# A change to a kernel

A Trainium2 kernel in Tile for eight cores. Each change is traced through the code before it is run; then its result is given, and at the end why.

## The inputs

From the reference program:

~~~python
D_MODEL = 1024
BATCH = 1
SEQ = 512
DEPTH = 1
N_META = 16
BLOCK = 128
N_PAD = BLOCK - N_META
EPS = 1e-6
N_BRANCH = 4
SB_DIM = 64
SB_HEADS = D_MODEL // 128
SB_W = SB_HEADS * SB_DIM
RET_QK = 64
RET_V = 128
RET_HEADS = D_MODEL // 256
RET_QK_W = RET_HEADS * RET_QK
RET_V_W = RET_HEADS * RET_V
RW_DIM = 64
RW_HEADS = D_MODEL // 128
RW_W = RW_HEADS * RW_DIM
RW_W_LORA = 64
RW_A_LORA = 64
RW_V_LORA = 32
RW_G_LORA = 128
RW_IN = 3 * RW_W + RW_W_LORA + RW_A_LORA + RW_G_LORA
RW_LN_EPS = 64e-5
SW_DIM = 64
SW_QH = D_MODEL // 128
SW_KVH = SW_QH // 4
SW_G = SW_QH // SW_KVH
SW_Q_W = SW_QH * SW_DIM
SW_KV_W = SW_KVH * SW_DIM
WINDOW = 128
D_FF = 4 * D_MODEL
IN_SIZES = (SB_W, SB_W, SB_W,
            RET_QK_W, RET_QK_W, RET_V_W, RET_V_W,
            RW_IN,
            SW_Q_W, SW_KV_W, SW_KV_W,
            N_BRANCH * D_MODEL)
N_IN = 3 * SB_W + 2 * RET_QK_W + 2 * RET_V_W + RW_IN + SW_Q_W + 2 * SW_KV_W + N_BRANCH * D_MODEL
~~~

The reference program's inputs, by name, type and shape, before any split over the cores:

~~~text
x: bfloat16 [1, 512, 1024]
meta: bfloat16 [16, 1024]
norm1_g: bfloat16 [1, 1024]
w_in: bfloat16 [1, 1024, 9728]
rw_mu: bfloat16 [1, 1792]
rw_w0: bfloat16 [1, 512]
rw_w2: bfloat16 [1, 64, 512]
rw_a0: bfloat16 [1, 512]
rw_a2: bfloat16 [1, 64, 512]
rw_g2: bfloat16 [1, 128, 512]
rw_kk: bfloat16 [1, 512]
rw_ka: bfloat16 [1, 512]
rw_rk: bfloat16 [1, 8, 64]
rw_ln_g: bfloat16 [1, 512]
rw_ln_b: bfloat16 [1, 512]
rw_v0: bfloat16 [0, 512]
rw_v1: bfloat16 [0, 1024, 32]
rw_v2: bfloat16 [0, 32, 512]
sw_qn_g: bfloat16 [1, 64]
sw_kn_g: bfloat16 [1, 64]
sw_sink: bfloat16 [1, 8]
p_sb: bfloat16 [1, 512, 1024]
p_ret: bfloat16 [1, 512, 1024]
p_rw: bfloat16 [1, 512, 1024]
p_sw: bfloat16 [1, 512, 1024]
w_o: bfloat16 [1, 1024, 1024]
norm2_g: bfloat16 [1, 1024]
w_up: bfloat16 [1, 1024, 4096]
w_down: bfloat16 [1, 4096, 1024]
~~~

## The kernel

This version passes the check below.

~~~python
from contextlib import contextmanager
import numpy as np
import ml_dtypes
import concourse.bass as bass
import concourse.tile as tile
from concourse import mybir
BF = mybir.dt.bfloat16
F32 = mybir.dt.float32
U16 = mybir.dt.uint16
A = mybir.AluOpType
AF = mybir.ActivationFunctionType
AX = mybir.AxisListType
ALL8 = ("core_a", "core_b", "hbm")
GROUPS = [list(range(8))]
C0 = -0.5 * float(np.exp(-0.5))
NEG = -1.0e30
def input_shard_spec():
    last = (None, None, ALL8)
    vec = (None, ALL8)
    return {
        "rw_w0": vec, "rw_a0": vec, "rw_kk": vec, "rw_ka": vec, "rw_ln_g": vec, "rw_ln_b": vec,
        "rw_w2": last, "rw_a2": last, "rw_g2": last, "rw_rk": (None, ALL8, None),
        "sw_sink": vec,
        "p_sb": last, "p_ret": last, "p_rw": last, "p_sw": last,
        "w_up": last, "w_down": last,
    }
def _tables():
    bf = ml_dtypes.bfloat16
    s = np.arange(128)[:, None]
    t = np.arange(128)[None, :]
    ident = np.eye(128, dtype=np.float32)
    strict = (s < t).astype(np.float32)
    incl = (s <= t).astype(np.float32)
    cb = np.concatenate([ident, -strict, incl, strict, incl], axis=1).astype(bf)
    lev = []
    for l in range(7):
        b = 1 << l
        same = (s // (2 * b)) == (t // (2 * b))
        lev.append((same & (s % (2 * b) < b) & (t % (2 * b) >= b)))
    cm = np.zeros((128, 7, 2, 64), np.uint16)
    for l in range(7):
        b = 1 << l
        hi = (np.arange(128) // b) % 2 == 1
        cm[:, l, 0] = lev[l].T[:, ~hi]
        cm[:, l, 1] = lev[l][:, hi]
    cm = cm.reshape(128, -1)
    bias = np.full((8, 128, 384), NEG, np.float32)
    p = np.arange(128)[:, None]
    j = np.arange(128)[None, :]
    for h in range(8):
        sl = 2.0 ** (-8.0 * (h + 1) / 8)
        bias[h, :, 0:128] = np.where(p - j >= 0, -sl * (p - j), NEG)
        bias[h, :, 240:256] = 0.0
        bias[h, :, 256:384] = np.where(p + 128 - j < 128, -sl * (p + 128 - j), NEG)
    tm = np.zeros((128, 2, 129), np.float32)
    tt = np.arange(129)[None, :]
    tm[:, 1] = (s < tt).astype(np.float32) - (s < 64).astype(np.float32)
    tm[:, 0] = tm[:, 1] * (s >= 112)
    dec = np.zeros((8, 2, 528), np.float64)
    i = np.arange(528) - 264
    for c in range(8):
        g = np.log(1.0 - 2.0 ** (-5.0 - (c // 2)))
        dec[c, 0] = np.exp(g * i)
        dec[c, 1] = np.exp(-g * i) * 0.125
    return cb, cm, ident, bias, dec.astype(np.float32), tm.reshape(128, 258)
def build(tc, ins, outs, dbg=None):
    nc = tc.nc
    cb_np, cm_np, id_np, bias_np, dec_np, tm_np = _tables()
    d_cb = nc.inline_tensor(cb_np, name="t_cb")
    d_cm = nc.inline_tensor(cm_np, name="t_cm")
    d_id = nc.inline_tensor(id_np, name="t_id")
    d_bias = nc.inline_tensor(bias_np, name="t_bias")
    d_dec = nc.inline_tensor(dec_np, name="t_dec")
    d_tm = nc.inline_tensor(tm_np, name="t_tm")
    d_cs = nc.inline_tensor(tm_np.sum(0, keepdims=True).astype(ml_dtypes.bfloat16), name="t_cs")
    pid = nc.sync.partition_id()
    with tc.sbuf_pool(name="sb", bufs=1) as P, tc.psum_pool(name="ps", bufs=1) as PP:
        def sb(shape, dt, name, tag=None, bufs=1):
            return P.tile(shape, dt, name=name, tag=tag or name, bufs=bufs)
        cnt = [0]
        def pair(tag="B"):
            return bank(tag=tag + "0"), bank(tag=tag + "1")
        def bank(dt=F32, tag="bank"):
            cnt[0] += 1
            return PP.tile([128, 512] if dt == F32 else [128, 1024], dt, name=f"pk{cnt[0]}", tag=tag, bufs=2 if tag == "bank" else 1)
        turn = [0]
        def any_bank(dt=F32):
            turn[0] += 1
            return bank(dt, ("bank", "mix", "B0", "B1", "bank", "rwk", "A0", "A1")[turn[0] % 8])
        pinned = [False]
        last = [None]
        def behind(ins, prev):
            tc.add_manual_dep(ins.ins, prev.ins.name, mybir.DependencyInfo(mybir.DependencyClass.NoSync, mybir.DependencyReason.DATA), reason="order")
        def pin(ins):
            if pinned[0]:
                if last[0] is not None:
                    behind(ins, last[0])
                last[0] = ins
            return ins
        def mm(out, lhsT, rhs, start=True, stop=True):
            return pin(nc.tensor.matmul(out, lhsT, rhs, start=start, stop=stop))
        def tp(out, in_, idn):
            return pin(nc.tensor.transpose(out, in_, idn))
        @contextmanager
        def later(n=3000):
            was = pinned[0]
            pinned[0] = False
            with tc.high_priority(offset=-n):
                yield
            pinned[0] = was
        dma = nc.sync.dma_start
        onesb = sb([128, 1], BF, "onesb")
        nc.vector.memset(onesb[:], 1.0)
        warm = sb([128, 1], BF, "warm")
        nc.scalar.activation(warm[:], onesb[:], AF.Tanh)
        wz = sb([128, 512], BF, "wz")
        nc.vector.memset(wz[:], 0.0)
        pwz = bank(tag="mix")
        for i in range(18):
            nc.tensor.matmul(pwz[:], wz[:, 0:128], wz[:], start=True, stop=True)
        X = sb([128, 4, 1024], BF, "X")
        FR = sb([128, 4, 1024], BF, "FR")
        XM = sb([128, 1024], BF, "XM")
        nc.vector.memset(XM[:], 0.0)
        xr = ins["x"][0].rearrange("(b p) d -> p b d", p=128)
        g1b = FR[:, 2]
        dma(X[:, 0], xr[:, 0])
        dma(XM[112:128, :], ins["meta"][:, :])
        nc.scalar.dma_start(g1b, ins["norm1_g"][0].partition_broadcast(128))
        dma(X[:, 1], xr[:, 1])
        CB = sb([128, 640], BF, "CB")
        ident = CB[:, 0:128]
        mask4 = CB[:, 128:640]
        nc.scalar.dma_start(ident, d_cb[:, 0:128])
        dma(X[:, 2], xr[:, 2])
        dma(X[:, 3], xr[:, 3])
        wi = ins["w_in"][0].rearrange("(k p) n -> p k n", p=128)
        WZ = sb([128, 8, 640], BF, "WZ")
        WT = sb([128, 8, 512], BF, "WT")
        WG = sb([128, 8, 4, 128], BF, "WG")
        WV2 = sb([128, 8, 64], BF, "WV2")
        def wseg(dst, off):
            dma(dst, wi[:, :, bass.ds(off, dst.shape[-1])])
        PV = sb([128, 16], BF, "PV")
        PL = sb([128, 16], BF, "PL")
        PF = sb([128, 16], F32, "PF")
        nc.vector.memset(PV[:], 0.0)
        nc.vector.memset(PL[:], 0.0)
        mu = ins["rw_mu"][0]
        def pcol(q, t, c, lo, hi, src):
            q(t[lo:hi, c:c + 1], src.unsqueeze(1))
        sd = nc.scalar.dma_start
        gp = nc.gpsimd.dma_start
        W2X = sb([65, 64], BF, "W2X")
        A2X = sb([128, 64], BF, "A2X")
        pcol(gp, PV, 1, 0, 128, mu[1536:1664])
        pcol(gp, PV, 4, 0, 64, ins["rw_a0"][0])
        pcol(gp, PV, 5, 0, 64, ins["rw_kk"][0])
        pcol(gp, PV, 6, 0, 64, ins["rw_ka"][0])
        sd(W2X[0:64, :], ins["rw_w2"][0])
        sd(W2X[64:65, :], ins["rw_w0"][:, :])
        sd(A2X[64:128, :], ins["rw_a2"][0])
        dma(WZ[:, :, 128:384], wi[:, :, 4608:4864])
        pcol(dma, PV, 0, 0, 64, mu[bass.ds(pid * 64, 64)])
        pcol(dma, PV, 0, 64, 128, mu[bass.ds(pid * 64 + 512, 64)])
        wseg(WZ[:, :, 0:64], pid * 64 + 3072)
        wseg(WZ[:, :, 64:128], pid * 64 + 3584)
        TM = sb([128, 2, 129], F32, "TM")
        dma(TM[:], d_tm[:, :].rearrange("p (a t) -> p a t", a=2))
        CSX = sb([65, 2, 129], BF, "CSX")
        dma(CSX[64:65], d_cs[:, :].rearrange("p (a t) -> p a t", a=2))
        dma(mask4, d_cb[:, 128:640])
        wseg(WT[:, :, 448:512], pid * 64 + 4096)
        BR = sb([128, 6, 64], BF, "BR")
        dma(BR[:, 0], mu[bass.ds(pid * 64 + 1024, 64)].partition_broadcast(128))
        CM = sb([128, 7, 2, 64], U16, "CM")
        dma(CM[:], d_cm[:, :].rearrange("p (l a t) -> p l a t", l=7, a=2))
        wseg(WT[:, :, 0:64], pid * 64 + 1024)
        wseg(WT[:, :, 64:128], (pid // 4) * 64 + 5504)
        wseg(WT[:, :, 128:192], pid * 64 + 2048)
        wseg(WT[:, :, 192:256], (pid // 2) * 128 + (1 - pid % 2) * 64 + 2048)
        wseg(WT[:, :, 256:320], pid * 64 + 2560)
        wseg(WT[:, :, 320:384], pid * 64 + 4864)
        wseg(WT[:, :, 384:448], (pid // 4) * 64 + 5376)
        wseg(WZ[:, :, 512:576], pid * 64)
        wseg(WZ[:, :, 576:640], pid * 64 + 512)
        wseg(WZ[:, :, 384:448], (pid // 2) * 64 + 1536)
        wseg(WZ[:, :, 448:512], (pid // 2) * 64 + 1792)
        DEC = sb([128, 528], F32, "DEC")
        for q in range(2):
            dma(DEC[64 * q:64 * q + 64, :], d_dec[bass.ds(pid, 1), q, :][0].partition_broadcast(64))
        SWB = sb([128, 384], F32, "SWB")
        dma(SWB[:], d_bias[bass.ds(pid, 1), :, :][0])
        IDF = sb([128, 128], F32, "IDF")
        dma(IDF[:], d_id[:, :])
        for b in range(4):
            wseg(WG[:, :, b], pid * 128 + 5632 + 1024 * b)
        PW = sb([128, 2, 8, 128], BF, "PW")
        for p0, j0, n in ((0, 0, "p_sb"), (64, 0, "p_ret"), (64, 1, "p_rw"), (0, 1, "p_sw")):
            dma(PW[p0:p0 + 64, j0], ins[n][0].rearrange("(r p) n -> p r n", p=64))
        XO = sb([64, 1024], BF, "XO")
        dma(XO[:], ins["x"][0, bass.ds(pid * 64, 64), :])
        WU = sb([128, 8, 512], BF, "WU")
        dma(WU[:], ins["w_up"][0].rearrange("(k p) n -> p k n", p=128))
        WD = sb([128, 32, 128], BF, "WD")
        dma(WD[:], ins["w_down"][0].rearrange("(k p) n -> p k n", p=128))
        PM = sb([128, 8], F32, "PM")
        mh = sb([128, 16], F32, "mh")
        nc.gpsimd.memset(mh[:], -0.5)
        hT = sb([128, 8, 641], BF, "hT")
        nc.gpsimd.memset(hT[:, :, 0:113], 0.0)
        th = sb([65, 640], BF, "th")
        nc.gpsimd.memset(th[:], 0.0)
        nc.gpsimd.memset(th[64:65, :], 1.0)
        ssx = sb([128, 5], F32, "ssx")
        junk = FR[:, 3]
        rsx = sb([128, 5], F32, "rsx")
        pinned[0] = True
        hc = {}
        pza = zt_ps = None
        hi_ = {}
        def h_stat(c):
            src = XM[:] if c == 0 else X[:, c - 1]
            nc.scalar.activation(junk, src, AF.Square, accum_out=ssx[:, c:c + 1])
            v = nc.vector.tensor_scalar(out=ssx[:, c:c + 1], in0=ssx[:, c:c + 1], scalar1=1.0 / 1024, scalar2=1e-6, op0=A.mult, op1=A.add)
            if c > 1:
                behind(v, hi_[c - 2])
            return nc.gpsimd.tensor_tensor(out=rsx[:, c:c + 1], in0=ssx[:, c:c + 1], in1=mh[:, 0:1], op=A.pow)
        def h_block(c):
            src = XM[:] if c == 0 else X[:, c - 1]
            H = FR[:, c % 2]
            hi_[c] = nc.vector.scalar_tensor_tensor(out=H, in0=src, scalar=rsx[:, c:c + 1], in1=g1b, op0=A.mult, op1=A.mult)
            pt = bank(BF)
            for k in range(8):
                tp(pt[:, k * 128:(k + 1) * 128], H[:, k * 128:(k + 1) * 128], ident)
            pv = pt[:].rearrange("p (k t) -> p k t", k=8)
            if c == 0:
                behind(nc.vector.tensor_copy(hT[:, :, 113:129], pv[:, :, 112:128]), hi_[0])
            else:
                nc.scalar.copy(hT[:, :, 1 + 128 * c:129 + 128 * c], pv)
        def z_block(ps, col, c):
            main, meta = ps
            o = meta[:, 0:16] if c == 0 else main[:, 128 * c - 128:128 * c]
            lo, hi = (113, 129) if c == 0 else (128 * c + 1, 128 * c + 129)
            for k in range(8):
                mm(o, WZ[:, k, col:col + 128], hT[:, k, lo:hi], start=(k == 0), stop=(k == 7))
        pwa = pair("A")
        prk = pair("B")
        h_stat(0)
        for c in range(5):
            if c < 4:
                lastpow = h_stat(c + 1)
            h_block(c)
            if c > 0:
                z_block(pwa, 128, c - 1)
                z_block(prk, 0, c - 1)
        lasth = hi_[4]
        z_block(pwa, 128, 4)
        z_block(prk, 0, 4)
        with tc.issue_after(lastpow.ins):
            pcol(gp, PL, 0, 0, 128, mu[1664:1792])
            pcol(gp, PL, 1, 0, 64, ins["rw_rk"][0, 0])
            gp(BR[:, 1], ins["rw_ln_g"][0].partition_broadcast(128))
            gp(BR[:, 2], ins["rw_ln_b"][0].partition_broadcast(128))
            gp(BR[:, 3], ins["sw_qn_g"][0].partition_broadcast(128))
            gp(BR[:, 4], ins["sw_kn_g"][0].partition_broadcast(128))
            gp(BR[:, 5, 0:1], ins["sw_sink"][0].partition_broadcast(128))
            G2 = sb([128, 64], BF, "G2")
            gp(G2[:], ins["rw_g2"][0])
            N2 = sb([128, 8], BF, "N2")
            gp(N2[:], ins["norm2_g"][0].rearrange("(k p) -> p k", p=128))
            onesf = sb([128, 528], F32, "onesf")
            nc.gpsimd.memset(onesf[:], 1.0)
            KR = sb([64, 5, 2, 128], BF, "KR")
            BK = sb([64, 5, 2, 128], BF, "BK")
            sqk = sb([64, 640], BF, "sqk")
            rkp = sb([64, 640], BF, "rkp")
            for tt in (KR, BK):
                nc.gpsimd.memset(tt[:, 0, :, 0:112], 0.0)
            nc.gpsimd.memset(sqk[:, 0:112], 0.0)
            nc.gpsimd.memset(rkp[:, 0:112], 0.0)
            T = sb([128, 5, 128], BF, "T")
            TT = sb([128, 5, 128], BF, "TT")
            XS = sb([128, 5, 128], BF, "XS")
            nc.gpsimd.memset(XS[:], 0.0)
            for tt in (T, TT):
                nc.gpsimd.tensor_copy(tt[:], ident.unsqueeze(1).to_broadcast([128, 5, 128]))
        def shift_mix(ps, m, m1, out):
            main, meta = ps
            t = sb([128, 528], F32, f"smt{cnt[0]}", "smt", 2)
            nc.scalar.activation(t[:, 0:16], meta[:, 0:16], AF.Identity, scale=m1)
            nc.scalar.activation(t[:, 16:528], main[:], AF.Identity, scale=m1)
            nc.vector.tensor_copy(out[:, 0:1], t[:, 0:1])
            nc.vector.scalar_tensor_tensor(out=out[:, 1:17], in0=meta[:, 0:16], scalar=m, in1=t[:, 1:17], op0=A.mult, op1=A.add)
            nc.vector.scalar_tensor_tensor(out=out[:, 17:528], in0=main[:, 0:511], scalar=m, in1=t[:, 17:528], op0=A.mult, op1=A.add)
        with tc.issue_after(lasth.ins):
            nc.vector.tensor_copy(PF[:], PV[:])
            nc.vector.tensor_scalar(out=PM[:, 0:3], in0=PF[:, 0:3], scalar1=-1.0, scalar2=1.0, op0=A.mult, op1=A.add)
            nc.vector.tensor_scalar(out=PM[:, 3:5], in0=PF[:, 3:5], scalar1=0.5, scalar2=None, op0=A.mult)
            nc.vector.tensor_scalar(out=PM[:, 5:6], in0=PF[:, 6:7], scalar1=0.5, scalar2=None, op0=A.mult)
            nc.vector.tensor_scalar(out=PM[:, 6:7], in0=PF[:, 6:7], scalar1=-0.5, scalar2=1.0, op0=A.mult, op1=A.add)
            wv2f = sb([128, 64], BF, "wv2f")
            WV1 = sb([128, 8, 64], BF, "WV1")
            nc.vector.tensor_scalar(out=wv2f[:], in0=BR[:, 0], scalar1=-1.0, scalar2=1.0, op0=A.mult, op1=A.add)
            nc.vector.tensor_tensor(out=WV2[:], in0=WT[:, :, 448:512], in1=BR[:, 0].unsqueeze(1).to_broadcast([128, 8, 64]), op=A.mult)
            nc.vector.tensor_tensor(out=WV1[:], in0=WT[:, :, 448:512], in1=wv2f[:].unsqueeze(1).to_broadcast([128, 8, 64]), op=A.mult)
        VR = sb([128, 5, 64], BF, "VR")
        V4 = sb([128, 5, 256], BF, "V4")
        QK = sb([128, 5, 128], F32, "QK")
        sbg = sb([128, 4, 64], BF, "sbg")
        tbg = sb([128, 4, 64], F32, "tbg")
        GT = sb([128, 4, 512], BF, "GT")
        YT = sb([128, 2, 512], BF, "YT")
        YP = ((0, 0), (64, 0), (64, 1), (0, 1))
        def flip(src, bidx, tag="mix"):
            pt = bank(BF, tag)
            for i in range(4):
                tp(pt[0:64, i * 128:i * 128 + 128], src[:, i], ident)
            p0, j0 = YP[bidx]
            nc.scalar.copy(YT[p0:p0 + 64, j0], pt[0:64, 0:512])
        def rv():
            pv_ = bank()
            for c in range(5):
                for k in range(8):
                    mm(pv_[:, c * 64:c * 64 + 64], hT[:, k, 1 + c * 128:129 + c * 128], WV1[:, k], start=(k == 0), stop=False)
                    if k % 4 == 3:
                        yield
                for k in range(8):
                    mm(pv_[:, c * 64:c * 64 + 64], hT[:, k, c * 128:128 + c * 128], WV2[:, k], start=False, stop=(k == 7))
                    if k % 4 == 3:
                        yield
            nc.scalar.copy(VR[:], pv_[:, 0:320].rearrange("p (c e) -> p c e", c=5))
        def zt(ps, col):
            main, meta = ps
            for k in range(8):
                mm(meta[:, 0:16], WZ[:, k, col:col + 128], hT[:, k, 113:129], start=(k == 0), stop=(k == 7))
            yield
            for k in range(8):
                mm(main[:], WZ[:, k, col:col + 128], hT[:, k, 129:641], start=(k == 0), stop=(k == 7))
                yield
        def tok(c):
            pw = bank()
            for k in range(8):
                mm(pw[:, 0:448], hT[:, k, 1 + c * 128:129 + c * 128], WT[:, k, 0:448], start=(k == 0), stop=(k == 7))
                yield
            nc.scalar.copy(V4[:, c], pw[:, 0:256])
            nc.scalar.copy(QK[:, c], pw[:, 320:448])
            if c > 0:
                nc.scalar.activation(tbg[:, c - 1], pw[:, 256:320], AF.Tanh, scale=0.5)
                nc.vector.scalar_tensor_tensor(out=sbg[:, c - 1], in0=tbg[:, c - 1], scalar=1.0, in1=pw[:, 256:320], op0=A.add, op1=A.mult)
        def gate(b):
            pz = bank(tag="A" + str(b % 2))
            for k in range(8):
                mm(pz[:], WG[:, k, b], hT[:, k, 129:641], start=(k == 0), stop=(k == 7))
                yield
            nc.scalar.activation(GT[:, b], pz[:], AF.Tanh, scale=0.5)
        cgd = sb([128, 528], BF, "cgd")
        sg = sb([128, 528], BF, "sg")
        PLF = sb([128, 4], F32, "PLF")
        lg = sb([128, 4, 64], F32, "lg")
        qb = sb([128, 4, 64], F32, "qb")
        def rw_gate():
            ps = pair()
            yield from zt(ps, 256)
            with later(500):
                behind(nc.vector.tensor_copy(PLF[:, 0:1], PL[:, 0:1]), mark[0])
                behind(nc.vector.tensor_scalar(out=PLF[:, 1:2], in0=PL[:, 0:1], scalar1=-1.0, scalar2=1.0, op0=A.mult, op1=A.add), mark[0])
                shift_mix(ps, PLF[:, 0:1], PLF[:, 1:2], cgd)
                nc.scalar.activation(cgd[:], cgd[:], AF.Tanh, scale=0.5)
                nc.gpsimd.tensor_scalar(out=sg[:], in0=cgd[:], scalar1=0.5, scalar2=0.5, op0=A.mult, op1=A.add)
                nc.gpsimd.tensor_tensor(out=rkp[:, 112:640], in0=cr, in1=kp[:], op=A.mult)
                pgt = bank(tag="mix")
                for i in range(4):
                    mm(pgt[:, i * 64:i * 64 + 64], sg[:, 16 + i * 128:144 + i * 128], G2[:])
                for c in range(1, 5):
                    mm(pgt[:, 256 + c:257 + c], rkp[:, c * 128:(c + 1) * 128], PL[0:64, 1:2])
                bon = sb([128, 4], F32, "bon")
                nc.vector.tensor_copy(bon[:], pgt[:, 257:261])
                pgv = pgt[:, 0:256].rearrange("p (c e) -> p c e", c=4)
                for i in range(4):
                    nc.vector.scalar_tensor_tensor(out=qb[:, i], in0=VR[:, i + 1], scalar=bon[:, i:i + 1], in1=BR[:, 2], op0=A.mult, op1=A.add)
                nc.vector.tensor_tensor(out=lg[:], in0=pgv, in1=BR[:, 1].unsqueeze(1).to_broadcast([128, 4, 64]), op=A.mult)
                nc.vector.tensor_tensor(out=qb[:], in0=pgv, in1=qb[:], op=A.mult)
        qT = sb([64, 640], BF, "sbq")
        kT = sb([64, 640], BF, "sbk")
        SBT = sb([128, 2, 1281], F32, "SBT")
        Am = [sb([128, 640], BF, f"sba{i}") for i in range(2)]
        AT = [sb([128, 640], BF, f"sbt{i}") for i in range(2)]
        def sb_block(i):
            n = 128 * (i + 1)
            w, s, a, at = SBT[:, i % 2, 0:640], SBT[:, i % 2, 640:1281], Am[i % 2], AT[i % 2]
            if i < 2:
                nc.gpsimd.memset(a[:, 0:112], 0.0)
            ps, pm = pair()
            mm(pm[:, 0:16], qT[:, 128 + 128 * i:256 + 128 * i], kT[:, 112:128])
            mm(ps[:, 0:n], qT[:, 128 + 128 * i:256 + 128 * i], kT[:, 128:128 + n])
            nc.scalar.activation(w[:, 112:128], pm[:, 0:16], AF.Tanh, scale=0.0625)
            nc.scalar.activation(w[:, 128:128 + n], ps[:, 0:n], AF.Tanh, scale=0.0625)
            nc.gpsimd.affine_select(out=w[:, n:128 + n], in_=w[:, n:128 + n], pattern=[[-1, 128]], compare_op=A.is_gt, fill=-1.0, base=0, channel_multiplier=1)
            nc.gpsimd.tensor_scalar(out=w[:, 112:128 + n], in0=w[:, 112:128 + n], scalar1=-0.5, scalar2=0.5, op0=A.mult, op1=A.add)
            nc.gpsimd.memset(s[:, 128 + n:129 + n], 1.0)
            nc.vector.tensor_tensor_scan(out=s[:, 127 + n:111:-1], data0=w[:, 127 + n:111:-1], data1=onesf[:, 0:16 + n], initial=1.0, op0=A.mult, op1=A.mult)
            nc.gpsimd.tensor_tensor(out=a[:, 112:128 + n], in0=s[:, 113:129 + n], in1=s[:, 112:128 + n], op=A.subtract)
            pt = bank(BF, "mix")
            for j in range(i + 2):
                tp(pt[:, j * 128:j * 128 + 128], a[:, j * 128:j * 128 + 128], ident)
            nc.scalar.copy(at[:, 0:128 + n], pt[:, 0:128 + n])
            po = bank(tag="mix")
            for j in range(i + 2):
                mm(po[0:64, 0:128], V4[:, j, 0:64], at[:, j * 128:j * 128 + 128], start=(j == 0), stop=(j == i + 1))
            nc.scalar.copy(YT[0:64, 0, i * 128:i * 128 + 128], po[0:64, 0:128])
        rqk = sb([128, 528], BF, "rqk")
        rkk = sb([64, 528], BF, "rkk")
        RP = sb([128, 5, 512], BF, "RP")
        kpad = sb([64, 128], BF, "kpad")
        ssr = sb([128, 4], F32, "ssr")
        jk2 = sb([128, 128], BF, "jk2")
        YRE = sb([128, 4, 64], BF, "YRE")
        def retention():
            nc.gpsimd.memset(RP[:, 0], 0.0)
            nc.gpsimd.memset(kpad[:], 0.0)
            nc.gpsimd.tensor_copy(kpad[:, 112:128], rkk[:, 0:16])
            for c in range(5):
                q0 = max(c - 1, 0) * 128
                pp_ = bank(tag="A" + str(c % 2))
                lhs = kpad[:] if c == 0 else rkk[:, 16 + (c - 1) * 128:16 + c * 128]
                mm(pp_[:, q0:512], lhs, rqk[0:64, 16 + q0:528])
                if c == 0:
                    nc.scalar.copy(RP[:, 0], pp_[:])
                else:
                    nc.vector.tensor_tensor(out=RP[:, c, q0:q0 + 128], in0=pp_[:, q0:q0 + 128], in1=mask4[:, 128:256], op=A.mult)
                    if c < 4:
                        nc.scalar.copy(RP[:, c, q0 + 128:512], pp_[:, q0 + 128:512])
            pro = bank(tag="rwk")
            for i in range(4):
                for c in range(i + 2):
                    mm(pro[:, i * 128:i * 128 + 128], RP[:, c, i * 128:i * 128 + 128], V4[:, c, 128:256], start=(c == 0), stop=(c == i + 1))
            for i in range(4):
                nc.scalar.activation(jk2[:], pro[:, i * 128:i * 128 + 128], AF.Square, accum_out=ssr[:, i:i + 1])
            nc.vector.tensor_scalar(out=ssr[:], in0=ssr[:], scalar1=4.0 / 128, scalar2=4e-6, op0=A.mult, op1=A.add)
            nc.gpsimd.tensor_tensor(out=ssr[:], in0=ssr[:], in1=mh[:, 0:4], op=A.pow)
            for i in range(4):
                nc.vector.scalar_tensor_tensor(out=YRE[:, i], in0=pro[:, i * 128:i * 128 + 64], scalar=ssr[:, i:i + 1], in1=sbg[:, i], op0=A.mult, op1=A.mult)
            flip(YRE, 1, "rwk")
        qks = sb([128, 10, 64], F32, "qks")
        rqk10 = sb([128, 10], F32, "rqk10")
        gqk = sb([128, 64], F32, "gqk")
        sq_ = sb([64, 640], F32, "swq")
        sk_ = sb([64, 640], F32, "swk")
        sm = sb([128, 4, 4], F32, "sm")
        sink32 = sb([128, 1], F32, "sink32")
        L = [sb([128, 384], F32, f"swl{i}") for i in range(4)]
        PN = [sb([128, 384], BF, f"swp{i}") for i in range(4)]
        PT = [sb([128, 384], BF, f"swt{i}") for i in range(2)]
        YSW = sb([128, 4, 64], BF, "YSW")
        def sw_norm():
            qk10 = QK[:].rearrange("p c (a e) -> p (c a) e", a=2)
            nc.gpsimd.tensor_copy(sink32[:], BR[:, 5, 0:1])
            nc.gpsimd.tensor_tensor(out=gqk[:], in0=BR[:, 3], in1=BR[:, 4], op=A.mult)
            nc.gpsimd.tensor_tensor(out=qks[:], in0=qk10, in1=qk10, op=A.mult)
            nc.vector.tensor_reduce(out=rqk10[:], in_=qks[:], axis=AX.X, op=A.add)
            nc.vector.tensor_scalar(out=rqk10[:], in0=rqk10[:], scalar1=1.0 / 64, scalar2=1e-6, op0=A.mult, op1=A.add)
            nc.gpsimd.tensor_tensor(out=rqk10[:], in0=rqk10[:], in1=mh[:, 0:10], op=A.pow)
            nc.vector.tensor_tensor(out=qk10, in0=qk10, in1=rqk10[:].unsqueeze(2).to_broadcast([128, 10, 64]), op=A.mult)
            nc.vector.scalar_tensor_tensor(out=QK[:, :, 64:128], in0=QK[:, :, 64:128], scalar=0.125, in1=gqk[:].unsqueeze(1).to_broadcast([128, 5, 64]), op0=A.mult, op1=A.mult)
            pt, pt4 = bank(), bank()
            for c in range(4):
                tp(pt[:, c * 128:c * 128 + 128], QK[:, c], IDF[:])
            tp(pt4[:, 0:128], QK[:, 4], IDF[:])
            nc.scalar.copy(sq_[:, 0:512], pt[0:64, :])
            nc.vector.tensor_copy(sk_[:, 0:512], pt[64:128, :])
            nc.scalar.copy(sq_[:, 512:640], pt4[0:64, 0:128])
            nc.vector.tensor_copy(sk_[:, 512:640], pt4[64:128, 0:128])
        def sw_blocks(i):
            return [i + 1, 0] + ([i] if i else [])
        def sw_logits(g):
            for i in (2 * g, 2 * g + 1):
                blocks = sw_blocks(i)
                n = 128 * len(blocks)
                ps = bank()
                for j, c in enumerate(blocks):
                    mm(ps[:, j * 128:j * 128 + 128], sq_[:, 128 * (i + 1):128 * (i + 2)], sk_[:, c * 128:c * 128 + 128])
                nc.vector.tensor_tensor(out=L[i][:, 0:n], in0=ps[:, 0:n], in1=SWB[:, 0:n], op=A.add)
                nc.vector.tensor_reduce(out=sm[:, 0, i:i + 1], in_=L[i][:, 0:n], axis=AX.X, op=A.max)
            gs = slice(2 * g, 2 * g + 2)
            nc.vector.tensor_scalar(out=sm[:, 1, gs], in0=sm[:, 0, gs], scalar1=sink32[:], scalar2=-1.0, op0=A.max, op1=A.mult)
            for i in (2 * g, 2 * g + 1):
                n = 128 * len(sw_blocks(i))
                nc.scalar.activation(PN[i][:, 0:n], L[i][:, 0:n], AF.Exp, bias=sm[:, 1, i:i + 1], accum_out=sm[:, 2, i:i + 1])
            nc.scalar.activation(sm[:, 3, gs], sm[:, 1, gs], AF.Exp, bias=sink32[:])
        def sw_out():
            nc.vector.tensor_tensor(out=sm[:, 2], in0=sm[:, 2], in1=sm[:, 3], op=A.add)
            nc.vector.reciprocal(sm[:, 2], sm[:, 2])
            pso = bank(tag="B0")
            for i in range(4):
                blocks = sw_blocks(i)
                n = 128 * len(blocks)
                pt = bank(BF)
                for j in range(len(blocks)):
                    tp(pt[:, j * 128:j * 128 + 128], PN[i][:, j * 128:j * 128 + 128], ident)
                nc.vector.tensor_copy(PT[i % 2][:, 0:n], pt[:, 0:n])
                for j, c in enumerate(blocks):
                    mm(pso[:, i * 64:i * 64 + 64], PT[i % 2][:, j * 128:j * 128 + 128], V4[:, c, 64:128], start=(j == 0), stop=(j == len(blocks) - 1))
            mark[0] = nc.vector.tensor_tensor(out=YSW[:], in0=pso[:, 0:256].rearrange("p (c e) -> p c e", c=4), in1=sm[:, 2].unsqueeze(2).to_broadcast([128, 4, 64]), op=A.mult)
            flip(YSW, 3, "B1")
        def filler():
            yield from rv()
            yield from rw_gate()
            yield from tok(0)
            yield from tok(1)
            ps = pair()
            yield from zt(ps, 512)
            nc.scalar.copy(kT[:, 112:128], ps[1][64:128, 0:16])
            nc.vector.tensor_copy(qT[:, 128:640], ps[0][0:64, :])
            nc.scalar.copy(kT[:, 128:640], ps[0][64:128, :])
            with later():
                sb_block(0)
            yield from tok(2)
            with later():
                sb_block(1)
            yield from tok(3)
            with later():
                sb_block(2)
            yield from tok(4)
            with later():
                sb_block(3)
            assert rw_done[0]
            with later():
                sw_norm()
                sw_logits(0)
                sw_logits(1)
                sw_out()
            ps = pair("A")
            yield from zt(ps, 384)
            with later():
                nc.vector.tensor_tensor(out=rqk[:, 0:16], in0=ps[1][:, 0:16], in1=DEC[:, 0:16], op=A.mult)
                nc.vector.tensor_tensor(out=rqk[:, 16:528], in0=ps[0][:], in1=DEC[:, 16:528], op=A.mult)
                nc.vector.tensor_copy(rkk[:], rqk[64:128, :])
                retention()
            with later(6000):
                for b in range(4):
                    for _ in gate(b):
                        pass
        rw_done = [False]
        F = filler()
        FI = (1, 2)
        mark = [lasth]
        def fill(n):
            for _ in range(n):
                next(F, None)
        cwa = sb([128, 528], BF, "cwa")
        shift_mix(pwa, PF[:, 1:2], PM[:, 1:2], cwa)
        nc.scalar.activation(th[0:64, 112:640], cwa[0:64, :], AF.Tanh)
        fill(12)
        pw0 = bank(tag="rwk")
        for c in range(5):
            mm(pw0[:, c * 64:c * 64 + 64], th[:, c * 128:c * 128 + 128], W2X[:])
        ts1 = sb([128, 5, 64], F32, "ts1")
        tsf = ts1[:].rearrange("p c e -> p (c e)")
        nc.scalar.activation(tsf, pw0[:, 0:320], AF.Tanh, scale=0.5)
        crk = sb([128, 528], BF, "crk")
        shift_mix(prk, PF[:, 0:1], PM[:, 0:1], crk)
        ck = sb([64, 528], BF, "ck")
        ckk = sb([64, 528], BF, "ckk")
        cr = crk[0:64, :]
        nc.vector.tensor_copy(ck[:], crk[64:128, :])
        nc.vector.tensor_scalar(out=ckk[:], in0=ck[:], scalar1=PF[0:64, 5:6], scalar2=None, op0=A.mult)
        ta = sb([64, 528], BF, "ta")
        ps, pm = pair()
        mm(pm[0:64, 0:16], A2X[64:128, :], cwa[64:128, 0:16])
        mm(ps[0:64, :], A2X[64:128, :], cwa[64:128, 16:528])
        nc.scalar.activation(ta[:, 0:16], pm[0:64, 0:16], AF.Tanh, bias=PM[0:64, 4:5], scale=0.5)
        nc.scalar.activation(ta[:, 16:528], ps[0:64, :], AF.Tanh, bias=PM[0:64, 4:5], scale=0.5)
        fill(4)
        E = sb([64, 6, 129], BF, "E")
        Ei = sb([64, 6, 129], BF, "Ei")
        pD = pair("A")
        for c in range(5):
            o = pD[c // 3][0:64, (c % 3) * 129:(c % 3) * 129 + 129]
            mm(o, th[64:65, 0:64], CSX[64:65, min(c, 1)], start=True, stop=False)
            mm(o, ts1[:, c], TM[:, min(c, 1)], start=False, stop=True)
        for g, n in ((0, 3), (1, 2)):
            for ee, sc in ((E, C0), (Ei, -C0)):
                nc.scalar.activation(ee[:, 3 * g:3 * g + n].rearrange("p c t -> p (c t)"), pD[g][0:64, 0:n * 129], AF.Exp, scale=sc)
        Fc = sb([64, 4], F32, "Fc")
        kka = sb([64, 528], BF, "kka")
        mk = sb([64, 528], BF, "mk")
        kp = sb([64, 528], BF, "kp")
        nc.gpsimd.tensor_tensor(out=sqk[:, 112:640], in0=ckk[:], in1=ckk[:], op=A.mult)
        nc.vector.tensor_scalar(out=mk[:], in0=ta[:], scalar1=PM[0:64, 5:6], scalar2=PM[0:64, 6:7], op0=A.mult, op1=A.add)
        nc.vector.tensor_tensor(out=kp[:], in0=ck[:], in1=mk[:], op=A.mult)
        nc.vector.scalar_tensor_tensor(out=kka[:], in0=ta[:], scalar=1.0, in1=ckk[:], op0=A.add, op1=A.mult)
        fill(8)
        pn = bank(tag="rwk")
        for c in range(5):
            mm(pn[:, c:c + 1], sqk[:, c * 128:(c + 1) * 128], onesb[0:64, :])
        n2 = sb([128, 5], F32, "n2")
        nc.vector.tensor_scalar(out=n2[:], in0=pn[:, 0:5], scalar1=1e-24, scalar2=2.0, op0=A.max, op1=A.mult)
        nc.vector.reciprocal(n2[:], n2[:])
        def segs(dst, src, j, e, sh):
            yield dst[:, 0, j, 112:128], src[:, 0:16], e[:, 0, 112 + sh:128 + sh]
            for c in (1, 3):
                yield dst[:, c:c + 2, j, :], src[:, c * 128 - 112:c * 128 + 144].rearrange("p (c t) -> p c t", c=2), e[:, c:c + 2, sh:128 + sh]
        plan = [list(segs(KR, ckk, 0, E, 0)), list(segs(BK, kka, 0, Ei, 1)), list(segs(KR, cr, 1, E, 1)), list(segs(BK, kp, 1, Ei, 1))]
        for gi in (1, 0, 2):
            for pl in plan:
                o, a, e = pl[gi]
                mark[0] = nc.vector.tensor_tensor(out=o, in0=a, in1=e, op=A.mult)
        fill(3)
        QS = sb([128, 5, 512], BF, "QS")
        QR = sb([128, 5, 256], BF, "QR")
        for c, tag in ((1, "A0"), (2, "A1"), (0, "rwk"), (3, "A0"), (4, "A1")):
            pq = bank(tag=tag)
            fill(1)
            rhs = KR[:, c].rearrange("p a t -> p (a t)")
            mm(pq[:, 0:256], BK[:, c, 0], rhs)
            mm(pq[:, 256:512], BK[:, c, 1], rhs)
            nc.vector.scalar_tensor_tensor(out=QS[:, c, 0:256], in0=pq[:, 0:256], scalar=n2[:, c:c + 1], in1=mask4[:, 0:256], op0=A.mult, op1=A.mult)
            nc.scalar.copy(QR[:, c], pq[:, 256:512])
            with later(300):
                nc.gpsimd.tensor_tensor(out=QS[:, c, 256:512], in0=QR[:, c], in1=mask4[:, 256:512], op=A.mult)
        nc.vector.tensor_tensor(out=Fc[:].unsqueeze(2), in0=E[:, 0:4, 128:129], in1=Ei[:, 1:5, 0:1], op=A.mult)
        KT = sb([128, 5, 64], BF, "KTk")
        BT = sb([128, 5, 64], BF, "BTk")
        RH = sb([128, 5, 128], BF, "RH")
        def key_rows():
            ptk = bank(BF)
            for c in range(5):
                tp(ptk[:, c * 192:c * 192 + 64], KR[:, c, 0], ident[0:64, 0:64])
                tp(ptk[:, c * 192 + 64:c * 192 + 128], BK[:, c, 1], ident[0:64, 0:64])
                tp(ptk[:, c * 192 + 128:c * 192 + 192], BK[:, c, 0], ident[0:64, 0:64])
            pv3 = ptk[:, 0:960].rearrange("p (c j e) -> p c j e", c=5, j=3)
            nc.scalar.copy(RH[:, :, 0:64], pv3[:, :, 0])
            nc.scalar.copy(KT[:], pv3[:, :, 1])
            nc.vector.tensor_tensor(out=BT[:], in0=pv3[:, :, 2], in1=n2[:].unsqueeze(2).to_broadcast([128, 5, 64]), op=A.mult)
        def value_rows():
            pbv = bank()
            for c in range(5):
                mm(pbv[:, c * 64:c * 64 + 64], QS[:, c, 256:384], VR[:, c])
            nc.scalar.copy(RH[:, :, 64:128], pbv[:, 0:320].rearrange("p (c e) -> p c e", c=5))
        pinv = pair("A")
        pit = bank(tag="rwk")
        for lv in range(7):
            b = 1 << lv
            def half(ap, hi):
                return ap.rearrange("p c (n two b) -> p c n two b", two=2, b=b)[:, :, :, hi]
            def cols(ap):
                return ap.rearrange("p (c n b) -> p c n b", n=64 // b, b=b)
            g_ = []
            for gi, cs in enumerate(((0, 1, 2), (3, 4))):
                n = len(cs)
                c0, c1 = cs[0], cs[-1] + 1
                px = pinv[gi][:, 0:64 * n]
                pyt = pit[:, 192 * gi:192 * gi + 64 * n]
                th_, tth, xsh = half(T[:, c0:c1], 0), half(TT[:, c0:c1], 1), half(XS[:, c0:c1], 0)
                g_.append((cs, px, pyt, th_, tth, xsh))
                for i, c in enumerate(cs):
                    mm(px[:, i * 64:i * 64 + 64], QS[:, c, 0:128], th_[:, i])
                nc.scalar.copy(xsh, cols(px))
            fill(FI[0])
            if lv == 1:
                key_rows()
            if lv == 4:
                value_rows()
            for cs, px, pyt, th_, tth, xsh in g_:
                for i, c in enumerate(cs):
                    mm(px[:, i * 64:i * 64 + 64], TT[:, c], xsh[:, i])
                for i, c in enumerate(cs):
                    mm(pyt[:, i * 64:i * 64 + 64], XS[:, c], tth[:, i])
            for k in range(2):
                for cs, px, pyt, th_, tth, xsh in g_:
                    mk_ = CM[:, lv, k].rearrange("p (n b) -> p n b", b=b).unsqueeze(1).to_broadcast([128, len(cs), 64 // b, b])
                    mark[0] = nc.vector.copy_predicated((th_, tth)[k], mk_, cols((px, pyt)[k]))
            fill(FI[1])
        UN = sb([128, 5, 128], BF, "UN")
        pu = pair("A")
        for c in range(5):
            mm(pu[c // 4][:, (c % 4) * 128:(c % 4) * 128 + 128], TT[:, c], RH[:, c])
        nc.scalar.activation(UN[:, 0:4], pu[0][:].rearrange("p (c e) -> p c e", c=4), AF.Identity, scale=-1.0)
        nc.scalar.activation(UN[:, 4], pu[1][:, 0:128], AF.Identity, scale=-1.0)
        fill(3)
        RTP = sb([64, 4, 128], BF, "RTP")
        PHT = sb([64, 3, 64], BF, "PHT")
        GS = sb([64, 4, 64], BF, "GS")
        pph = bank(tag="rwk")
        for i in range(3):
            c = i + 1
            mm(pph[0:64, i * 64:i * 64 + 64], UN[:, c, 0:64], BT[:, c])
        nc.vector.tensor_tensor(out=PHT[:], in0=pph[0:64, 0:192].rearrange("p (c e) -> p c e", c=3), in1=ident[0:64, 0:64].unsqueeze(1).to_broadcast([64, 3, 64]), op=A.add)
        pr = bank(tag="A0")
        def state(c):
            o = bank(tag="A1" if c % 2 == 0 else "rwk")[0:64, 0:64]
            if c > 0:
                mm(o, PHT[:, c - 1], GS[:, c - 1], start=True, stop=False)
            mm(o, KT[:, c], VR[:, c], start=(c == 0), stop=False)
            mm(o, BT[:, c], UN[:, c, 64:128], start=False, stop=True)
            nc.vector.tensor_scalar(out=GS[:, c], in0=o, scalar1=Fc[:, c:c + 1], scalar2=None, op0=A.mult)
        state(0)
        for i in range(4):
            c = i + 1
            mm(pr[0:64, i * 128:i * 128 + 128], UN[:, c, 0:64], QS[:, c, 128:256], start=True, stop=False)
            mm(pr[0:64, i * 128:i * 128 + 128], ident[0:64, 0:64], KR[:, c, 1], start=False, stop=True)
        nc.scalar.copy(RTP[:], pr[0:64, 0:512].rearrange("p (c e) -> p c e", c=4))
        for c in range(1, 4):
            state(c)
            fill(2)
        YRW = sb([128, 4, 64], BF, "YRW")
        yn = sb([128, 4, 64], F32, "yn")
        bst = sb([128, 4, 6], F32, "bst")
        bag = sb([128, 4, 2], F32, "bag")
        py = bank(tag="rwk")
        for i in range(4):
            c = i + 1
            ysl = py[:, i * 64:i * 64 + 64]
            mm(ysl, RTP[:, i], GS[:, i], start=True, stop=False)
            mm(ysl, QS[:, c, 384:512], VR[:, c], start=False, stop=False)
            mm(ysl, QS[:, c, 128:256], UN[:, c, 64:128], start=False, stop=True)
        rst = sb([128, 4], F32, "rst")
        for i in range(4):
            nc.vector.bn_stats(bst[:, i], py[:, i * 64:i * 64 + 64])
        for i in range(4):
            nc.vector.bn_aggr(bag[:, i], bst[:, i])
        nc.vector.tensor_scalar(out=rst[:].unsqueeze(2), in0=bag[:, :, 1:2], scalar1=64e-5, scalar2=None, op0=A.add)
        nc.gpsimd.tensor_tensor(out=rst[:], in0=rst[:], in1=mh[:, 0:4], op=A.pow)
        fill(12)
        pinned[0] = False
        for i in range(4):
            nc.vector.scalar_tensor_tensor(out=yn[:, i], in0=py[:, i * 64:i * 64 + 64], scalar=bag[:, i, 0:1], in1=lg[:, i], op0=A.subtract, op1=A.mult)
        for i in range(4):
            nc.vector.scalar_tensor_tensor(out=YRW[:, i], in0=yn[:, i], scalar=rst[:, i:i + 1], in1=qb[:, i], op0=A.mult, op1=A.add)
        flip(YRW, 2, "rwk")
        rw_done[0] = True
        fill(1000)
        def gather(cc, q, dst, src, pat="R p f -> S p R f"):
            r = cc.sems[q]
            cc.wait_inc(r, cc.remote_dma_broadcast_einops(dst, src, remote_sem=r, repeat=pat), acquire=[dst])
        def a2a(cc, q, dst, src):
            r = cc.sems[q]
            cc.wait_inc(r, cc.remote_dma_broadcast_einops(dst, src, remote_sem=r, rearrange="R p S f -> S p R f"), acquire=[dst])
        YG = [sb([128, 8, 512], BF, "YG0", "X"), sb([128, 8, 512], BF, "YG1", "WT")]
        with tc.collective(replica_groups=GROUPS, shared_outs=[YG[0][:], YG[1][:]], sems=3) as cc:
            gather(cc, 0, YG[1][64:128], YT[64:128, 1])
            gather(cc, 1, YG[0][:], YT[:, 0])
            gather(cc, 2, YG[1][0:64], YT[0:64, 1])
        acc = sb([128, 512], BF, "acc", "swq")
        gm = sb([128, 512], BF, "gm", "swk")
        mT = sb([128, 512], BF, "mT")
        order = (2, 0, 1, 3)
        for b in order:
            pp_ = any_bank()
            for r in range(8):
                p0, j0 = YP[b]
                mm(pp_[:], PW[p0:p0 + 64, j0, r], YG[j0][p0:p0 + 64, r], start=(r == 0), stop=(r == 7))
            dst = acc if b == order[0] else gm
            nc.vector.scalar_tensor_tensor(out=dst[:], in0=GT[:, b], scalar=1.0, in1=pp_[:], op0=A.add, op1=A.mult)
            if b == order[3]:
                nc.vector.tensor_tensor(out=mT[:], in0=acc[:], in1=gm[:], op=A.add)
            elif b != order[0]:
                nc.vector.tensor_tensor(out=acc[:], in0=acc[:], in1=gm[:], op=A.add)
        WO = [sb([128, 4, 1024], BF, f"WO{i}", t) for i, t in enumerate(("FR", "WZ"))]
        for i in range(2):
            dma(WO[i][:], ins["w_o"][0].rearrange("(k p) n -> p k n", p=128)[:, 4 * i:4 * i + 4])
        pinned[0] = True
        last[0] = None
        def keep_warm(n):
            for i in range(n):
                mm(any_bank()[:], wz[:, 0:128], wz[:])
        keep_warm(8)
        MG = sb([128, 8, 64], BF, "MG")
        XX = sb([128, 2, 8, 4, 64], BF, "XX", "SBT")
        with tc.collective(replica_groups=GROUPS, shared_outs=[MG[:], XX[:]], sems=3) as cc:
            a2a(cc, 0, MG[:], mT[:].rearrange("p (s f) -> p s f", s=8))
            N2F = sb([128, 8], F32, "N2F")
            behind(nc.vector.tensor_copy(N2F[:], N2[:]), mark[0])
            for k in range(8):
                behind(nc.vector.tensor_scalar(out=WU[:, k], in0=WU[:, k], scalar1=N2F[:, k:k + 1], scalar2=None, op0=A.mult), mark[0])
            XTO = sb([128, 512], BF, "XTO")
            ptx = any_bank(BF)
            for m in range(8):
                tp(ptx[:, m * 64:m * 64 + 64], XO[:, m * 128:m * 128 + 128], ident[0:64, 0:64])
            nc.scalar.copy(XTO[:], ptx[:, 0:512])
            X2T = sb([128, 512], BF, "X2T")
            for hf in range(2):
                po_ = any_bank()
                for m in range(4):
                    for k in range(8):
                        d0 = (hf * 4 + m) * 128
                        mm(po_[:, m * 64:m * 64 + 64], WO[k // 4][:, k % 4, d0:d0 + 128], MG[:, k], start=(k == 0), stop=(k == 7))
                hs = slice(hf * 256, hf * 256 + 256)
                nc.vector.scalar_tensor_tensor(out=X2T[:, hs], in0=po_[:, 0:256], scalar=0.5, in1=XTO[:, hs], op0=A.mult, op1=A.add)
                gather(cc, 1 + hf, XX[:, hf].rearrange("p r m t -> p r (m t)"), X2T[:, hs])
        U = sb([128, 4, 512], BF, "U", "RP")
        rl = sb([128, 4, 512], BF, "rl", "QS")
        UG = [sb([128, 8, 512], BF, f"UG{f}", t) for f, t in enumerate(("X", "WT", "WG", "hT"))]
        OGt = sb([128, 4, 8, 128], BF, "OGt", "WZ")
        OS = sb([128, 4, 128], BF, "OS")
        with tc.collective(replica_groups=GROUPS, shared_outs=[g[:] for g in UG] + [OGt[:]], sems=8) as cc:
            keep_warm(6)
            pus = [any_bank() for f in range(4)]
            for hf, f in ((0, 0), (0, 1), (1, 0), (1, 1), (0, 2), (1, 2), (0, 3), (1, 3)):
                for m in range(4):
                    k = hf * 4 + m
                    mm(pus[f][:], WU[:, k, f * 128:f * 128 + 128], XX[:, hf, :, m], start=(k == 0), stop=(k == 7))
                if hf:
                    nc.scalar.activation(rl[:, f], pus[f][:], AF.Relu)
                    nc.vector.tensor_tensor(out=U[:, f], in0=rl[:, f], in1=rl[:, f], op=A.mult)
                    gather(cc, f, UG[f][:], U[:, f])
            SQX = sb([128, 2, 4, 512], BF, "SQX", "FR")
            sqv = [SQX[:, hf].rearrange("p m (r t) -> p r m t", r=8) for hf in range(2)]
            nc.scalar.activation(sqv[0], XX[:, 0], AF.Square)
            nc.vector.tensor_tensor(out=sqv[1], in0=XX[:, 1], in1=XX[:, 1], op=A.mult)
            XW = sb([128, 512], BF, "XW")
            dma(XW[:].rearrange("p (a r b t) -> p a r b t", a=1, r=8, b=1), XX[:, bass.ds(pid // 4, 1), :, bass.ds(pid % 4, 1), :])
            r2 = sb([128, 4], F32, "r2")
            x2t = sb([128, 4, 128], F32, "x2t")
            pd = [any_bank() for i in range(4)]
            def down(f, i):
                for r in range(8):
                    mm(pd[i][:, 0:128], UG[f][:, r, i * 128:i * 128 + 128], WD[:, 4 * r + f], start=(f == 0 and r == 0), stop=(f == 3 and r == 7))
            for i in range(4):
                down(0, i)
            pss = any_bank()
            for i in range(4):
                for k in range(8):
                    mm(pss[:, i:i + 1], SQX[:, k // 4, k % 4, i * 128:i * 128 + 128], onesb[:], start=(k == 0), stop=(k == 7))
            nc.vector.tensor_scalar(out=r2[:], in0=pss[:, 0:4], scalar1=1.0 / 1024, scalar2=1e-6, op0=A.mult, op1=A.add)
            nc.vector.reciprocal(r2[:], r2[:])
            ptx = any_bank(BF)
            for i in range(4):
                tp(ptx[:, i * 128:i * 128 + 128], XW[:, i * 128:i * 128 + 128], ident)
            nc.scalar.copy(x2t[:].rearrange("p i f -> p (i f)"), ptx[:, 0:512])
            for i in range(4):
                down(1, i)
            for i in range(4):
                down(2, i)
                down(3, i)
                nc.vector.scalar_tensor_tensor(out=OS[:, i], in0=pd[i][:, 0:128], scalar=r2[:, i:i + 1], in1=x2t[:, i], op0=A.mult, op1=A.add)
                gather(cc, 4 + i, OGt[:, i], OS[:, i])
                dma(outs[0][0, i * 128:i * 128 + 128, :].rearrange("p (r f) -> p r f", r=8), OGt[:, i])
        if dbg:
            for nm, t in (("YT", YT), ("mT", mT), ("x2t", x2t), ("T", T), ("QS", QS), ("UN", UN), ("GS", GS), ("VR", VR), ("KR", KR), ("BK", BK), ("hT", hT), ("YRW", YRW), ("X2T", X2T)):
                if nm in dbg:
                    nc.sync.dma_start(dbg[nm], t[:])
def kernel(tc, ins, outs):
    build(tc, ins, outs)
~~~

## The check

Each version is built for the chip and then run in the instruction-level simulator with its race detector on. The run must end, and the outputs must be finite and agree with the reference within bounds. A version can fail by a data race, a semaphore race, a deadlock, NaN or inf, wrong values, a read of memory that it has not written, or a refusal by the build. The simulator fills memory that was never written with NaN and refuses most reads of bytes that still belong to an earlier tile. Tile gives a tile its slot at its first write; tiles of one tag take their slots in the order in which the code first writes them, while other ready work may be reordered; a deadlock over slots is found when the kernel is built.

## Change 1, to the kernel above

~~~diff
--- before.py
+++ after.py
@@ -746,6 +746,8 @@
         gm = sb([128, 512], BF, "gm", "swk")
         mT = sb([128, 512], BF, "mT")
         order = (2, 0, 1, 3)
+        pinned[0] = True
+        last[0] = None
         for b in order:
             pp_ = any_bank()
             for r in range(8):
@@ -760,11 +762,10 @@
         WO = [sb([128, 4, 1024], BF, f"WO{i}", t) for i, t in enumerate(("FR", "WZ"))]
         for i in range(2):
             dma(WO[i][:], ins["w_o"][0].rearrange("(k p) n -> p k n", p=128)[:, 4 * i:4 * i + 4])
-        pinned[0] = True
-        last[0] = None
         def keep_warm(n):
+            pz = any_bank()
             for i in range(n):
-                mm(any_bank()[:], wz[:, 0:128], wz[:])
+                mm(pz[:], wz[:, 0:128], wz[:])
         keep_warm(8)
         MG = sb([128, 8, 64], BF, "MG")
         XX = sb([128, 2, 8, 4, 64], BF, "XX", "SBT")
@@ -790,21 +791,27 @@
                 nc.vector.scalar_tensor_tensor(out=X2T[:, hs], in0=po_[:, 0:256], scalar=0.5, in1=XTO[:, hs], op0=A.mult, op1=A.add)
                 gather(cc, 1 + hf, XX[:, hf].rearrange("p r m t -> p r (m t)"), X2T[:, hs])
         U = sb([128, 4, 512], BF, "U", "RP")
-        rl = sb([128, 4, 512], BF, "rl", "QS")
-        UG = [sb([128, 8, 512], BF, f"UG{f}", t) for f, t in enumerate(("X", "WT", "WG", "hT"))]
+        rl = sb([128, 2, 512], BF, "rl", "QS")
+        UG = [sb([128, 8, 512], BF, f"UG{f}", t) for f, t in enumerate(("X", "WT", "WG"))]
+        UH = sb([128, 2, 8, 256], BF, "UH", "hT")
+        UG += [UH[:, 0], UH[:, 1]]
         OGt = sb([128, 4, 8, 128], BF, "OGt", "WZ")
         OS = sb([128, 4, 128], BF, "OS")
-        with tc.collective(replica_groups=GROUPS, shared_outs=[g[:] for g in UG] + [OGt[:]], sems=8) as cc:
+        with tc.collective(replica_groups=GROUPS, shared_outs=[g[:] for g in UG[0:3]] + [UH[:], OGt[:]], sems=9) as cc:
             keep_warm(6)
             pus = [any_bank() for f in range(4)]
-            for hf, f in ((0, 0), (0, 1), (1, 0), (1, 1), (0, 2), (1, 2), (0, 3), (1, 3)):
+            for hf, f in ((0, 0), (1, 0), (0, 1), (1, 1), (0, 2), (1, 2), (0, 3), (1, 3)):
                 for m in range(4):
                     k = hf * 4 + m
                     mm(pus[f][:], WU[:, k, f * 128:f * 128 + 128], XX[:, hf, :, m], start=(k == 0), stop=(k == 7))
                 if hf:
-                    nc.scalar.activation(rl[:, f], pus[f][:], AF.Relu)
-                    nc.vector.tensor_tensor(out=U[:, f], in0=rl[:, f], in1=rl[:, f], op=A.mult)
-                    gather(cc, f, UG[f][:], U[:, f])
+                    nc.scalar.activation(rl[:, f % 2], pus[f][:], AF.Relu)
+                    nc.vector.tensor_tensor(out=U[:, f], in0=rl[:, f % 2], in1=rl[:, f % 2], op=A.mult)
+                    if f < 3:
+                        gather(cc, f, UG[f][:], U[:, f])
+                    else:
+                        for th_ in range(2):
+                            gather(cc, 3 + th_, UG[3 + th_][:], U[:, 3, th_ * 256:th_ * 256 + 256])
             SQX = sb([128, 2, 4, 512], BF, "SQX", "FR")
             sqv = [SQX[:, hf].rearrange("p m (r t) -> p r m t", r=8) for hf in range(2)]
             nc.scalar.activation(sqv[0], XX[:, 0], AF.Square)
@@ -816,7 +823,7 @@
             pd = [any_bank() for i in range(4)]
             def down(f, i):
                 for r in range(8):
-                    mm(pd[i][:, 0:128], UG[f][:, r, i * 128:i * 128 + 128], WD[:, 4 * r + f], start=(f == 0 and r == 0), stop=(f == 3 and r == 7))
+                    mm(pd[i][:, 0:128], (UG[f][:, r, i * 128:i * 128 + 128] if f < 3 else UG[3 + i // 2][:, r, (i % 2) * 128:(i % 2) * 128 + 128]), WD[:, 4 * r + f], start=(f == 0 and r == 0), stop=(f == 3 and r == 7))
             for i in range(4):
                 down(0, i)
             pss = any_bank()
@@ -833,9 +840,11 @@
                 down(1, i)
             for i in range(4):
                 down(2, i)
+            keep_warm(3)
+            for i in range(4):
                 down(3, i)
                 nc.vector.scalar_tensor_tensor(out=OS[:, i], in0=pd[i][:, 0:128], scalar=r2[:, i:i + 1], in1=x2t[:, i], op0=A.mult, op1=A.add)
-                gather(cc, 4 + i, OGt[:, i], OS[:, i])
+                gather(cc, 5 + i, OGt[:, i], OS[:, i])
                 dma(outs[0][0, i * 128:i * 128 + 128, :].rearrange("p (r f) -> p r f", r=8), OGt[:, i])
         if dbg:
             for nm, t in (("YT", YT), ("mT", mT), ("x2t", x2t), ("T", T), ("QS", QS), ("UN", UN), ("GS", GS), ("VR", VR), ("KR", KR), ("BK", BK), ("hT", hT), ("YRW", YRW), ("X2T", X2T)):
~~~

### Trace

1. The diff, hunk by hunk.
   - (a) `pinned[0] = True` and `last[0] = None` move above the projection loop, so its 32 matmuls join the pinned TensorE chain.
   - (b) `keep_warm(n)` takes one `any_bank()` for all n matmuls. The PSUM tag rotation of every later tile shifts.
   - (c) `rl` shrinks from four planes to two, tag "QS".
   - (d) `UG` keeps three tiles (tags X, WT, WG). `UH` [128, 2, 8, 256] takes tag "hT", and its two halves become `UG[3]` and `UG[4]`.
   - (e) `shared_outs` lists `UH[:]`, and `sems` goes from 8 to 9.
   - (f) The up-projection order becomes f by f. The f = 3 gather splits into two token halves on semaphores 3 and 4.
   - (g) `down` picks the half for f = 3. All `down(2, i)` precede `keep_warm(3)`, and then the `down(3, i)` run. Output gathers use semaphores 5 to 8.

2. (a) Can pinning the projections close a cycle? `mm` adds a NoSync edge from each matmul to the previous pinned one, beginning at None. Order (2, 0, 1, 3) reads `YG[1][64:128]` (gather 0), `YG[0]` twice (gather 1), then `YG[1][0:64]` (gather 2). All three gathers were traced before the loop, from `YT` rows that the flips fill.
   Those flips came from `fill(1000)`, run after `pinned[0] = False`. `later` saves and restores that value, so nothing on that side waits on a projection. The edges all point forward in code order.

3. Do the gates get stuck behind the projections? `gate(b)` runs under `later(6000)`, unpinned, on A0/A1, and writes `GT[:, b]`, which each projection's `scalar_tensor_tensor` reads. The four projections take turns 1 to 4: mix, B0, B1, bank, so none holds A0 or A1. The gates need only `WG`, `hT` and their own banks, none of which waits for a projection result. If all projections run first on TensorE, the gates still run after them and the VectorE reads then proceed. The first pinned tile that needs A0 comes after the gates in code order and merely waits for them. No cycle.

4. (b) Rotation by hand, list (bank, mix, B0, B1, bank, rwk, A0, A1), index turn % 8:
   - 1 mix, 2 B0, 3 B1, 4 bank: projections.
   - 5 rwk: `keep_warm(8)`.
   - 6 A0: `ptx` for `XTO`.
   - 7 A1 and 8 bank: the two `po_`.
   - 9 mix: `keep_warm(6)`.
   - 10 B0, 11 B1, 12 bank, 13 rwk: `pus[0..3]`.
   - 14 A0, 15 A1, 16 bank, 17 mix: `pd[0..3]`.
   - 18 B0: `pss`. 19 B1: the second `ptx`.
   - 20 bank: `keep_warm(3)`.

5. Does any of these need a slot whose holder is released only later in the pinned chain? `pus[0]` on B0 follows projection b = 0, long read. `pd[0]` on A0 follows `ptx`, read by the `XTO` copy. `pd[1]` on A1 follows `po_` half 0, read by the `X2T` step. `pd[3]` on mix follows warm matmuls that nobody reads. `pss` follows `pus[0]` and `ptx` follows `pus[1]`, both released by their Relu. First writes per tag match code order: `pus` in f order, `pd` in i order in `down(0, i)`.

6. The tightest case is turn 20, since `pd[2]` is still accumulating in a "bank" slot. That tag has `bufs=2`: turn 16 is `pd[2]`, turn 12 was `pus[2]`. `pd[2]` reused the slot from turn 8 or 12, and every "bank" tile except `pd[2]` has been read by then: `po_` half 1 by `X2T`, `pus[2]` by `rl[:, 0]`. One slot is free, so the warm matmuls neither wait for `pd[2]` nor overwrite it.

7. Are repeated matmuls into one `pz` legal? Each is `mm(pz[:], wz[:, 0:128], wz[:])` with start and stop true: 512 fp32 columns, one bank, one engine. The Trainium skill's tensor engine page says matmuls start and complete in program order, so the overwrites are ordered. `wz` was memset at the start and its tag is used by nothing else. `pz` is never read.

8. (c) `rl[:, f % 2]`: Relu f = 2 overwrites the plane that VectorE squared for f = 0. Both operands are slices of one tile, so Tile tracks the write after read and generates the semaphore. The same holds for f = 3 against f = 1. The smaller tile fits the "QS" slot.

9. (d) `UH` takes 2·8·256·2 = 8192 bytes per partition; `hT` takes 8·641·2 = 10256. No growth. Old `hT` readers, the gates and earlier projections, are the same as those `UG3` succeeded. `UG[3 + th_][:]` slices an access pattern of [128, 8, 256]; `H[:, ...]`, with `H = FR[:, c % 2]`, already slices a sliced pattern. `th_` rebinds a local of the inverse loop that nothing later uses.

10. (f) Gather shapes: source `U[:, 3, 0:256]` is [128, 256] and destination [128, 8, 256] under "R p f -> S p R f", the sizes that `XX[:, hf]` rearranged and `X2T[:, hs]` have. Could core writes to `UH[:, 1]` race with reads of `UH[:, 0]`? The halves are disjoint: bytes 0 to 4095 and 4096 to 8191. Each gather has its own semaphore and acquires its own half.

11. Semaphore numbers: f = 0, 1, 2 use 0, 1, 2; the halves use 3 and 4; outputs use 5 + i, i = 0..3, giving 5 to 8. Nine distinct indices with `sems=9`, each used by one gather. A collision between `3 + th_` and the output gathers would need the old `4 + i`, which the diff changed to `5 + i`. No wait can be met by another gather's increments.

12. Accumulation in the up projection: per f, half 0 gives k = 0..3 with start at k = 0, half 1 gives k = 4..7 with stop at 7. Now (0,0),(1,0),(0,1)...(1,3) keeps half 0 before half 1 for each f. TensorE waits earlier for `XX[:, 1]`, whose source `X2T` depends only on `po_` matmuls earlier in the chain, on every core. No cross-core cycle.

13. (g) `down(3, i)`: i = 0 reads `UG[3][:, r, 0:128]`, i = 1 reads 128:256, i = 2 reads `UG[4][:, r, 0:128]`, i = 3 reads 128:256. Half th holds tokens th·256 onward, so token i·128 lies at (i % 2)·128 of half i // 2. Weight `WD[:, 4 * r + 3]` is unchanged. Start is at f = 0, r = 0; stop at f = 3, r = 7. The four `pd` lie in four banks and `pz` in another, so by the skill's PSUM page a start there clears no `pd` bits.

14. Outputs: `OS[:, i]` still reads `pd[i]` after `down(3, i)`, and `OGt[:, i]` is gathered and then stored as before, with the new semaphore. How the collective sets up a ninth semaphore is not printed; the count is small against the 256 per core.

15. Weighing: no fault was found. The riskiest new access is the `keep_warm(3)` bank while `pd[2]` is open; `bufs=2 if tag == "bank" else 1` closes it. Next is the split `UH` read, closed by `UG[3 + i // 2][:, r, (i % 2) * 128:...]`. The forecast is a pass, with remaining doubt in the unprinted collective code.

Verdict before the run: it passes the check (chance of passing: 88 in 100).

### Result

The version passed the check.

## Why change 1 passed

A near version deadlocked:

~~~text
concourse.bass_interp.DeadlockException: Deadlock detected!
Tile pk122_1750 (needed by I-1751, InstMatmult from kernel.py::101) is waiting for a slot of tag 'B0' of pool 'ps' (bufs=1); all of that tag's slots are held by pk114_1605.
If the tiles on a line above must be live at the same time, raise bufs= for their tag or give some of them another tag.
Core 0, ins I-1752, InstMatmult from kernel.py::101 deadlocked waiting for instruction I-1751, InstMatmult from kernel.py::101 to start in instruction I-1752
Core 0, ins I-1753, InstMatmult from kernel.py::101 deadlocked waiting for instruction I-1752, InstMatmult from kernel.py::101 to start in instruction I-1753
[cut]
~~~

From that version to this one:

~~~diff
--- before.py
+++ after.py
@@ -764,6 +764,7 @@
             dma(WO[i][:], ins["w_o"][0].rearrange("(k p) n -> p k n", p=128)[:, 4 * i:4 * i + 4])
         def keep_warm(n):
+            pz = any_bank()
             for i in range(n):
-                mm(any_bank()[:], wz[:, 0:128], wz[:])
+                mm(pz[:], wz[:, 0:128], wz[:])
         keep_warm(8)
         MG = sb([128, 8, 64], BF, "MG")
~~~

The easiest break is `keep_warm(3)`, which takes PSUM while all four `pd` tiles are open. In `any_bank`, the turn modulo 8 picks the tag.

With `pz = any_bank()` each call takes one turn. The `pd` tiles take turns 14 to 17 (A0, A1, bank, mix), and the last warm tile takes turn 20, "bank". That tag has `bufs=2`; `pd[2]` holds one slot. The earlier "bank" tiles, up to `pus[2]`, were read before, so the other slot comes free.

The near version takes a turn per matmul. Then `pd` has turns 26 to 29 (B0, B1, bank, rwk) and `keep_warm(3)` has turns 32 to 34 (bank, mix, B0). Turn 34 wants B0, which `pd[0]` holds with `bufs=1`. That gap of 8 turns matches the message: pk122 waits for 'B0', held by pk114. The code calls `bank` 88 times before the first `any_bank()`, so pk114 is turn 26, `pd[0]`, and pk122 is turn 34, the third warm tile.

`pd[0]` is released only after `down(3, 0)`, whose matmuls `pin` places behind the warm one; the message shows I-1752 waiting for I-1751.

The deciding rule, from code and message: a tile cannot wait for a slot whose holder finishes later in the same pinned order. The earlier kernel also used `any_bank()` per matmul, but called `keep_warm` at no point where `pd` was open.

On a chip. No chip run of this version is shown, and a pass in the simulator leaves that open.

The trace in hindsight. The forecast was right. Step 6 decided it, with the rotation of step 4, which recounts correctly. Step 2 is false in "from `YT` rows that the flips fill": `YT[0:64, 0]` is filled by `nc.scalar.copy` in `sb_block`. It is also false in "Those flips came from `fill(1000)`": `flip(YRW, 2, "rwk")` is called directly before it. Step 12 is false in "depends only on `po_` matmuls": `X2T` also reads `XTO[:, hs]`, and those matmuls read `MG`, which every core's push fills. Step 14 left open how a ninth semaphore is set up; the pass settles that `sems=9` builds and runs. Step 3's argument rests on printed lines, and the pass agrees with it.

To carry over. When warm-up matmuls are added between accumulation steps of open PSUM tiles, count the tag rotation to each new tile and check that its slot's holder is not released only by a later matmul of the same pinned chain.
